# A change to a kernel

A Trainium2 kernel in raw Bass. Each change is traced through the code before it is run; then its result is given, and at the end why.

## The inputs

From the reference program:

~~~python
D_MODEL = 1024
BATCH = 1
SEQ = 512
DEPTH = 2
N_MIXERS = 2
N_RG_LAYERS = (DEPTH + 1) // 2
N_NSA_LAYERS = DEPTH // 2
RMS_EPS = 1e-6
D_FF = 4 * D_MODEL
D_RNN = D_MODEL
RG_BLOCKS = 4
RG_BLOCK_W = D_RNN // RG_BLOCKS
CONV_W = 4
RG_C = 8.0
N_HEADS = 16
HEAD_DIM = D_MODEL // N_HEADS
N_KV_GROUPS = 4
HEADS_PER_GROUP = N_HEADS // N_KV_GROUPS
CMP_LEN = 32
CMP_STRIDE = 16
CMP_RATIO = CMP_LEN // CMP_STRIDE
SLC_LEN = 64
N_SELECT = 16
WINDOW = 512
Q_BLOCK = 128
Q_COLS = N_HEADS * HEAD_DIM
KV_COLS = N_KV_GROUPS * HEAD_DIM
GATE_COLS = 3 * N_HEADS
NSA_IN_COLS = Q_COLS + 6 * KV_COLS + GATE_COLS
ALIBI_MAX = 8.0
NEG_INF = -1e30
FORCE_BONUS = 1e4
CHUNK = 64
D_FF_2 = 2816
NORM_EPS = 1e-6
A_HEADS = 4
A_QK_DIM = 64
A_V_DIM = 2 * A_QK_DIM
A_WIDTH = A_HEADS * A_V_DIM
A_COLS = 3 * A_WIDTH
B_HEAD_DIM = 64
B_WIDTH = D_MODEL - A_WIDTH
B_HEADS = B_WIDTH // B_HEAD_DIM
B_DECAY_RANK = 64
B_A_RANK = 64
B_GATE_RANK = 128
B_VRES_RANK = 32
B_LN_EPS = 64e-5
C_HEADS = 4
def setup_inputs(seed=0):
    out = dict(first_inputs(seed))
    for name, value in second_inputs(seed + 1).items():
        if name != "x":
            out[name + "_2"] = value
    return out
def setup_inputs(seed=0):
    import zlib
    import numpy as np
    out = dict(_drawn_inputs(seed))
    spreads = {}
    factors = {'rg_b_a': 34.253,
     'rg_b_x': 8.0,
     'nsa_b_gate': 8.0,
     'nsa_pe_k': 64.0,
     'nsa_pe_v': 5.154,
     'rwkv_w_up_2': 6.517}
    for name, (base, spread) in spreads.items():
        noise = np.random.default_rng([zlib.crc32(name.encode()), seed]).standard_normal(out[name].shape)
        drawn = base * np.exp(spread * noise) if base else spread * noise
        out[name] = __import__('jax').numpy.asarray(drawn.astype(out[name].dtype))
    for name, factor in factors.items():
        out[name] = (out[name] * factor).astype(out[name].dtype)
    return out
~~~

## The kernel

This version passes the check below. Parts that the changes do not touch are left out, as marked.

~~~python
from contextlib import ExitStack
import math
import concourse.bass as bass
from concourse import mybir
F32 = mybir.dt.float32
F32R = mybir.dt.float32r
ACT = mybir.ActivationFunctionType
ALU = mybir.AluOpType
AX = mybir.AxisListType
P = 128
S = 512
D = 1024
KT = D // P
QT = S // P
CH = 2048
BIG = -1e30
EPS = 1e-6
HEADS, HD, GROUPS = 16, 64, 4
CMP_LEN, CMP_STRIDE = 32, 16
NC = S // CMP_STRIDE - 1
# ... lines 21 to 25 left out
def build(nc, a, out):
    ctx = ExitStack()
    with ctx:
        def sb(name, shape, dt=F32):
            return ctx.enter_context(nc.sbuf_tensor(name, shape, dt))
        def sem(name):
            return ctx.enter_context(nc.semaphore(name))
# ... lines 33 to 52 left out
        arena = sb("arena", [P, AR])
        pbank = [ctx.enter_context(nc.psum_tensor(f"bank{i}", [P, S], F32)) for i in range(8)]
# ... lines 55 to 111 left out
        def chain(ins):
            act_chain(ins)
# ... lines 114 to 161 left out
        PLAN = [("setup",), ("norm", None, 0, PG["mix"]), ("rg",), ("norm", None, 0, PG["ffn"]), ("ffn", "f0")]
# ... lines 163 to 227 left out
        before = [0]
# ... lines 229 to 266 left out
        def act_hi(e, n, i=None, dn=0, dt=0):
            if i is None and n >= TOTAL:
                return
            e.wait_ge(loaded[n % 2], at(landed[n], i, dn * 8))
            if n >= 2:
                e.wait_ge(tiles_out, at(before[n - 1], i, dt))
            e.activation(whi[:, n % 2, :], raw[:, n % 2, :], ACT.Copy).then_inc(hi_ready, 1)
        def dve_lo(e, n, i=None, dn=0, dt=0):
# ... lines 275 to 277 left out
            e.tensor_tensor(wlo[:, n % 2, :], raw[:, n % 2, :], whi[:, n % 2, :].bitcast(F32),
                            ALU.subtract).then_inc(lo_ready, 1)
# ... lines 280 to 283 left out
        def pe_chunk(pe, n, kt, mt, hi, lo, outs, free=None, i=None, dn=0, k0=0, first=True, last=True, off=0, ready=True):
# ... lines 285 to 287 left out
            for m in range(mt):
                if free:
                    free(m)
                for k in range(kt):
                    c = off + k * mt * P + m * P
# ... lines 293 to 360 left out
        def pool_weights(e, name, g, c, n, i, dn):
# ... lines 362 to 369 left out
            e.tensor_tensor(d[:, XS3], quarter(n, 0, 0), quarter(n, 0, 1), ALU.subtract).then_inc(w_sum, 1)
# ... lines 371 to 373 left out
            e.tensor_tensor(d[:, XS2], quarter(n, 0, 1), quarter(n, 0, 0), ALU.subtract).then_inc(w_sum, 1)
            e.wait_ge(w_sum, at(4 * y + 3, i, 4 * k))
            e.tensor_tensor(d[:, XS4], quarter(n, 1, 0), d[:, XS2], ALU.subtract).then_inc(w_sum, 1)
# ... lines 377 to 385 left out
        def dve_weights_rest(e, name, g, c, n, i):
# ... lines 387 to 389 left out
            e.tensor_tensor(x_lo[:, n % 2, :, :, :], wsum[(y - seven_base[name]) % 2], x_hi[:, n % 2, :, :, :].bitcast(F32), ALU.subtract)\
# ... lines 391 to 436 left out
        def pool_tokens(e, name):
# ... lines 438 to 440 left out
            for h in range(2):
# ... lines 442 to 444 left out
                e.tensor_tensor(v[T1], b12, v[TB11], ALU.subtract).then_inc(t_sum, 1)
                e.tensor_tensor(v[T3], v[TB22], b12, ALU.subtract).then_inc(t_sum, 1)
                e.wait_ge(t_sum, 8 * z + 4 * h + 1)
                e.tensor_tensor(v[T2], v[TB22], v[T1], ALU.subtract).then_inc(t_sum, 1)
                e.wait_ge(t_sum, 8 * z + 4 * h + 3)
                e.tensor_tensor(v[T4], v[TB21], v[T2], ALU.subtract).then_inc(t_sum, 1)
# ... lines 451 to 456 left out
        def dve_tokens_rest(e, name, ks):
            z = t_no[name]
            for k in ks:
                e.wait_ge(t_hi, 4 * z + k + 1)
                e.tensor_tensor(th[:, k, :, 0, :], th_raw[:, k, :, 0, :], th[:, k, :, 1, :].bitcast(F32), ALU.subtract)\
# ... lines 462 to 499 left out
        def act_ffn(e, name):
            f, b, bs = FFN[name], ffn_base[name], swi_base[name]
            def weights(g, n, i, dn, dt):
                if seven(name, g):
                    act_weights(e, name, g, 0, n, i, dn, dt)
                else:
                    act_hi(e, n, i, dn, dt)
            def gu_seven(g, n, i, dn, dt):
# ... lines 508 to 536 left out
                if f["swiglu"]:
                    act_hi(e, n + 2, i, dn, dt)
# ... lines 539 to 559 left out
            def gu(g, n, i, dn, dt):
# ... lines 561 to 563 left out
                if f["swiglu"]:
                    if g > 0:
                        act_hi(e, n + 2, i, dn, dt)
# ... lines 567 to 584 left out
            def down(g, n, i, dn, dt):
# ... lines 586 to 589 left out
                if i is not None or g < f["groups"] - 1:
                    act_hi(e, n + 2, i, dn, dt)
# ... lines 592 to 608 left out
        def dve_ffn(e, name, stage):
# ... lines 610 to 674 left out
            def u_low(g, i, js=(0, 1)):
                for j in js:
                    e.wait_ge(uhi_done, at(2 * (b + g) + j + 1, i, 4))
                    u = 2 * (g % 2) + j
                    e.tensor_tensor(u_lo[:, u, :], tmp[:, 2 + j, :], u_hi[:, u, :].bitcast(F32),
                                    ALU.subtract).then_inc(ulo_done, 1)
# ... lines 681 to 781 left out
        def dve_lo_piece(e, stage, q):
# ... lines 783 to 787 left out
            e.tensor_tensor(piece(wlo, n, q), piece(raw, n, q), piece(whi, n, q).bitcast(F32), ALU.subtract)\
# ... lines 789 to 812 left out
        def act_norm(e, stage, chain):
# ... lines 814 to 830 left out
            elif kind == "ffn":
# ... lines 832 to 835 left out
                act_hi(e, ends[stage - 1] + 1)
            elif kind == "setup":
                e.preload_act_table_set(LOGEXP)
                e.wait_ge(setup_out, 1)
                for k in range(KT):
                    if k == 4:
                        act_hi(e, 1)
# ... lines 843 to 848 left out
            else:
# ... lines 850 to 861 left out
                act_hi(e, ends[stage - 1] + 1)
            root_first = walks_two(stage) and PLAN[stage][1] is None
            if walks_two(stage):
                act_hi(e, ends[stage - 1] + 2)
                if not root_first:
                    act_hi(e, ends[stage - 1] + 3)
# ... lines 868 to 879 left out
            if root_first and kind != "setup":
                act_hi(e, ends[stage - 1] + 3)
# ... lines 882 to 947 left out
        def lo_tile(e, stage, k):
            sec, g0 = PLAN[stage][2:4]
            e.wait_ge(n_hi, KT * norm_no[stage] + k + 1)
            e.scalar_tensor_tensor(h_lo[:, k, :], x[:, k, :], gain(sec, g0 + k), h_hi[:, k, :].bitcast(F32),
                                   ALU.mult, ALU.subtract).then_inc(n_lo, 1)
        def dve_owed_tile(e, stage, k, chain, then=None):
# ... lines 954 to 967 left out
        def dve_owed_first(e, stage):
            kind, sec, g0, scale = PLAN[stage][1]
            j, f = owed_no[stage], kind == "f"
            nsec, n0 = PLAN[stage][2:4]
# ... lines 972 to 984 left out
            def low_part(part):
                e.wait_ge(*((n_hi_a, j + 1) if part == LEFT else (n_hi, KT * norm_no[stage] + 1)))
                e.scalar_tensor_tensor(h_lo[:, 0, part], x[:, 0, part], gain(nsec, n0), h_hi[:, 0, part].bitcast(F32),
                                       ALU.mult, ALU.subtract).then_inc(n_lo_a if part == LEFT else n_lo, 1)
# ... lines 989 to 1183 left out
        def act_out(e, name):
            for c in range(3):
                if c == 0 and name == "even_out":
                    out_hi_piece(e, 3)
                else:
                    act_hi(e, where[name] + c + 2)
# ... lines 1190 to 1231 left out
        def pe_rg(pe, stage):
            n0 = where["rg_in"]
            pe_first(pe, n0, stage)
            for c in range(2, 4):
                if c == 3:
                    pe.wait_ge(n_root, norm_no[stage])
                pe_chunk(pe, n0 + c, KT, 2, h_hi, h_lo, lambda m: pbank[2 * c + m][:, :])
# ... lines 1239 to 1271 left out
        def act_rg(e, chain):
# ... lines 1273 to 1295 left out
            n0 = where["rg_in"]
# ... lines 1297 to 1304 left out
            act_hi(e, n0 + 3)
# ... lines 1306 to 1313 left out
            act_hi(e, ng)
            act_hi(e, ng + 1)
# ... lines 1316 to 1318 left out
            for i in range(8):
# ... lines 1320 to 1328 left out
                elif i == 5:
                    act_hi(e, ny)
            act_hi(e, ny + 1)
# ... lines 1332 to 1337 left out
            act_hi(e, ny + 2)
# ... lines 1339 to 1342 left out
            act_hi(e, ny + 3)
# ... lines 1344 to 1351 left out
            act_hi(e, where["rg_out"])
# ... lines 1353 to 1362 left out
            act_hi(e, where["rg_out"] + 1)
            act_out(e, "rg_out")
        def dve_rg(e, stage, chain):
            n0, ng, ny = where["rg_in"], where["rg_gates"], where["rg_y"]
            c8 = small
            def x_low(t):
                e.wait_ge(rg_xhi, t + 1)
                e.tensor_tensor(u_lo[:, 2 * (t // 2 % 2) + t % 2, :], XB[:, t, :],
                                u_hi[:, 2 * (t // 2 % 2) + t % 2, :].bitcast(F32), ALU.subtract).then_inc(rg_xlo, 1)
# ... lines 1372 to 1386 left out
            def evict(t):
                e.wait_ge(tiles_out, before[n0 + t // 2] + t % 2 + 1)
# ... lines 1389 to 1409 left out
            dve_lo(e, n0 + 3)
# ... lines 1411 to 1441 left out
            def out_low(t):
                e.wait_ge(rg_yhi, t + 1)
                e.tensor_tensor(rg_low(t), Y[:, t, :], rg_high(t).bitcast(F32), ALU.subtract).then_inc(rg_ylo, 1)
# ... lines 1445 to 1454 left out
            dve_lo(e, where["rg_out"] + 1)
            dve_out(e, "rg_out", True, stage)
        def pool_rg(e):
            for j in range(2):
                ins = e.memset(PX[:, j, 0:3], 0.0)
            ins.then_inc(rg_pool, 1)
            for t in range(8):
                e.wait_ge(rg_sig, (5, 6, 7, 8, 13, 14, 15, 16)[t])
                e.wait_ge(rg_cv, t + 1)
                e.tensor_tensor(GI[:, t, :], GI[:, t, :], XB[:, t, :], ALU.mult).then_inc(rg_pool, 1)
            for t in range(8):
                e.wait_ge(rg_pool, 1 + t + 1)
                e.wait_ge(rg_root, t + 1)
                e.tensor_tensor(GI[:, t, :], GI[:, t, :], uz[:, t, :], ALU.mult).then_inc(rg_pool, 1)
        na_ev, na_gate = sem("na_ev"), sem("na_gate")
# ... lines 1470 to 1478 stand in the diff
        o = 0
        qT = tiles(o, 8); o += 8 * S
        zc = tiles(o, 4); o += 4 * S
        ksT = tiles(o, 2); o += 2 * S
        kwT = tiles(o, 2); o += 2 * S
        vs = tiles(o, QT, 256); o += QT * 256
        vw = tiles(o, QT, 256); o += QT * 256
        vrows = arena[:, o - 2 * QT * 256:o].rearrange("p (b t n) -> p t b n", b=2, t=QT)
        gates = tiles(o, QT, 48); o += QT * 48
        gz = tiles(o, 2, NC + 1); o += 2 * (NC + 1)
        kcT = tiles(o, 2, NC + 1); o += 2 * (NC + 1)
        vcbd = tiles(o, 2, P)[0:2 * (NC + 1)]; o += 2 * P
        dist = arena[:, o:o + S]; o += S
        cdist = tiles(o, QT, NC + 1); o += QT * (NC + 1)
        gw = tiles(o, KT, 48); o += KT * 48
# ... lines 1494 to 1499 left out
        cs = arena[:, o:o + 8 * (NC + 1)].rearrange("p (h q n) -> p h q n", h=2, q=QT); o += 8 * (NC + 1)
        mt = tiles(o, QT, 2 * (NC + 1)); o += QT * 2 * (NC + 1)
        csT = arena[:, o:o + S]; o += S
        ms = csT
        cmx = arena[:, o:o + 8]; o += 8
        csum = arena[:, o:o + 8]; o += 8
# ... lines 1506 to 1515 left out
        PAIRS = HEADS // 2
        STEPS = 2 * PAIRS
        VR = 2 * (NC + 1)
        tflat = tmp[:, :, :].rearrange("p t n -> p (t n)")
        fflat = fsum[:, :, :].rearrange("p t n -> p (t n)")
        PW = 10 * P
        prob = ((fflat[:, 0:PW], fflat[:, PW:2 * PW]), (fflat[:, 2 * PW:3 * PW], tflat[:, 0:PW]))
        probT = (tflat[:, PW:2 * PW], tflat[:, 2 * PW:3 * PW])
        Q_AT = (0, P, 3 * P, 6 * P)
        K_AT = (0, 4 * P, 7 * P, 9 * P)
        GROUPS = ((0,), (1,), (2, 3))
        unit_no = {}
        for n_ in range(STEPS):
# ... lines 1529 to 1548 left out
        def pool_nsa_early(e, chain):
# ... lines 1550 to 1558 left out
            e.dma_start(gw[:, :, :], cols(nsa_in, D + 6 * 256, 48)).then_inc(small_in, 16)
            e.dma_start(bgate, a["nsa_b_gate"].rearrange("o n -> n o")).then_inc(small_in, 16)
            chain(e.iota(dist, pattern=[[1, S]], base=-3 * P, channel_multiplier=-1,
                         allow_small_or_imprecise_dtypes=True))
            chain(e.affine_select(out=dist, in_=dist, compare_op=ALU.is_ge, fill=BIG, base=3 * P,
                                  pattern=[[-1, S]], channel_multiplier=1))
            chain(e.iota(cdist[:, :, 0:NC], pattern=[[-P, QT], [CMP_STRIDE, NC]], base=CMP_LEN - 1,
                         channel_multiplier=-1, allow_small_or_imprecise_dtypes=True))
            chain(e.affine_select(out=cdist[:, :, 0:NC], in_=cdist[:, :, 0:NC], compare_op=ALU.is_ge, fill=BIG,
                                  base=1 - CMP_LEN, pattern=[[P, QT], [-CMP_STRIDE, NC]], channel_multiplier=1))
        NSA_SMALL = ((a["nsa_w1_k"], a["nsa_w2_k"], a["nsa_pe_k"]), (a["nsa_w1_v"], a["nsa_w2_v"], a["nsa_pe_v"]))
        def pool_nsa(e, stage, chain):
            e.wait_ge(n_sum, norm_no[stage])
            chain(e.memset(tmp[:, :, :], 0.0))
            for h in range(2):
                r = slice(h * HD, h * HD + HD)
# ... lines 1575 to 1581 stand in the diff
                    e.wait_ge(sc_dve, unit_no[2 * j - 3, 3, 1] + 1)
# ... lines 1583 to 1588 stand in the diff
            pe.wait_ge(small_in, SMALL_NSA)
            pe.wait_ge(na_ev, 8)
            for z in range(2):
                ins = pe.transpose(pbank[7][:, z * 32:z * 32 + 32], perow[0:CMP_LEN, z, :], ident[0:32, 0:32])
            ins.then_inc(na_pe, 1)
        def gate_product(pe):
            pe.wait_ge(na_dve, 1)
            for k in range(KT):
                gk = slice(k * 48, k * 48 + 48)
                ins = three(pe, pbank[6][0:48, :], u_hi[:, 0, gk], u_lo[:, 0, gk], h_hi[:, k, :], h_lo[:, k, :], k == 0,
                            k == KT - 1)
            ins.then_inc(na_pe, 1)
        def block_product(pe, z, bank):
            o62 = pbank[bank][:, 0:2 * NC].rearrange("p (t n) -> p t n", t=2)
            pe.wait_ge(na_dve, 2 + z)
            if z:
                pe.wait_ge(na_ev, 11)
            for l in range(CMP_LEN):
                src = (zA, zB)[l // CMP_STRIDE][z]
                ins = pe.matmul(o62, w1bd[z][:, l, :], src[:, :, l:l + CMP_STRIDE * (NC - 1) + 1:CMP_STRIDE],
# ... lines 1609 to 1626 left out
        def pe_nsa(pe, stage):
# ... lines 1628 to 1641 left out
            def scores_cmp(n):
                j = n // 2
                free_bank(unit_no[n, "c", 1])
                for q in range(QT):
                    for hd in range(2):
                        r = slice(hd * HD, hd * HD + HD)
                        ins = pe.matmul(pbank[unit_bank[unit_no[n, "c", hd]]][:, 32 * q:32 * q + NC], qT[r, j, q * P:q * P + P],
                                        kcT[r, j // 4, 0:NC], start=True, stop=True)
# ... lines 1650 to 1655 left out
            n0 = where["nsa_in"]
            t = 0
            for c in range(10):
# ... lines 1659 to 1665 left out
                if c < 2:
                    if c == 0:
                        pe_first(pe, n0, stage)
# ... lines 1669 to 1672 left out
                if c < 8:
                    pe_chunk(pe, n0 + c, KT, 2, h_hi, h_lo, lambda m: pbank[(t + m) % 8][:, :], free)
                    t += 2
                else:
                    pe_rows(pe, n0 + c, c - 8, lambda m: pbank[ROW_BANK[m]][:, :], free_row,
                            first_step if c == 9 else None)
                if c == 4:
                    blocks_turn(pe)
                elif c == 5:
                    gate_product(pe)
                    block_product(pe, 0, 7)
                elif c == 6:
                    gate_turn(pe)
                    pe.wait_ge(na_act, 4)
                    pe.matmul(pbank[0][:, 0:2 * NC].rearrange("p (t n) -> p t n", t=2), w2bd[:, 0, :],
                              gz[:, :, 0:NC], start=True, stop=True).then_inc(na_pe, 1)
                    block_product(pe, 1, 2)
                elif c == 7:
                    value_product(pe)
            def turn(n, g):
# ... lines 1693 to 1702 stand in the diff
                            if g == 0:
                                pe.wait_ge((na_scaled, nb_scaled)[hd], 4 * n + q + 1)
                            w = Q_AT[q] + k * P
                            ins = pe.transpose(pbank[3 + hd][:, c:c + P], prob[n % 2][hd][:, w:w + P], ident[:, :])
                            c += P
                    ins.then_inc(pt_pe, 1)
# ... lines 1709 to 1718 stand in the diff
                    for hd in range(2):
                        G = 2 * (j // 4) + hd
                        ins = pe.matmul(pbank[5 + j % 2][hd * HD:hd * HD + HD, k * P:S], v[:, k, G * HD:G * HD + HD],
                                        probT[hd][:, K_AT[k]:K_AT[k] + (QT - k) * P], start=n % 2 == 0 and k == 0,
# ... lines 1723 to 1729 stand in the diff
                    ins = pe.transpose(pbank[5 + (j + 1) % 2][0:VR, q * P:q * P + P], mt[:, q, :], ident[:, :])
                ins.then_inc(mt_pe, 1)
            def values_cmp(j):
                pe.wait_ge(ms_act, j + 1)
                pe.matmul(pbank[5 + j % 2][:, :], vcbd[:, j // 4, :], ms[0:VR, :], start=False, stop=False)\
                    .then_inc(cv_pe, 1)
            no = where["nsa_out"]
            def out_part(k0, k1):
                s = no % 2
                if k0 == 0:
                    pe.wait_ge(lo_ready, no + 1)
                    pe.wait_ge(sc_dve, len(unit_no))
                for k in range(k0, k1):
                    pe.wait_ge(o_lo, k + 1)
                    for m in range(2):
                        w = k * 256 + m * P
                        ins = three(pe, pbank[m][:, :], whi[:, s, w:w + P], wlo[:, s, w:w + P], rg_high(k), rg_low(k),
                                    k == 0, k == KT - 1)
                        if k == KT - 1:
                            ins.then_inc(tiles_out, 1)
            pe.wait_ge(na_proj, 4)
            for n in range(1, STEPS + 2):
# ... lines 1752 to 1767 stand in the diff
                        out_part(2 * i - 4, 2 * i - 2)
                    elif n == STEPS + 1 and i == 0:
                        out_part(4, 7)
            out_part(7, 8)
            for c in range(1, 4):
                s = (no + c) % 2
                pe.wait_ge(lo_ready, no + c + 1)
                for m in range(2):
                    for k in range(KT):
                        w = k * 256 + m * P
                        ins = three(pe, pbank[2 * c + m][:, :], whi[:, s, w:w + P], wlo[:, s, w:w + P], rg_high(k), rg_low(k),
                                    k == 0, k == KT - 1)
                    ins.then_inc(tiles_out, 1)
        def act_nsa(e, chain):
            n0 = where["nsa_in"]
            def take_block(z, bank):
                e.wait_ge(na_pe, 3 + 3 * z)
                e.activation(gz[:, :, 0:NC], pbank[bank][:, 0:2 * NC].rearrange("p (t n) -> p t n", t=2),
                             ACT.Gelu_apprx_tanh).then_inc(na_act, 1)
            def exps(n, q):
                w = slice(Q_AT[q], Q_AT[q] + (q + 1) * P)
                for hd in range(2):
                    s_ = prob[n % 2][hd][:, w]
                    e.wait_ge(sc_dve, unit_no[n, q, hd] + 1)
                    e.activation(s_, s_, ACT.Exp, bias=negm[:, n % 2, 2 * q + hd:2 * q + hd + 1], scale=-1.0,
                                 accum_out=sums[:, n % 2, 2 * q + hd:2 * q + hd + 1]).then_inc(ex_act, 1)
            def scale_a(n, q):
                part = prob[n % 2][0][:, Q_AT[q]:Q_AT[q] + (q + 1) * P]
                e.wait_ge(wq_dve, 4 * n + q + 1)
                e.activation(part, part, ACT.Copy, scale=wq[:, n % 2, 2 * q:2 * q + 1]).then_inc(na_scaled, 1)
            for c in range(10):
                if c == 9:
                    for m in range(4):
                        e.wait_ge(tiles_out, before[n0 + c] + m + 1)
# ... lines 1802 to 1808 stand in the diff
                    e.wait_ge(small_in, SMALL_NSA)
                    e.activation(u_hi[:, 0, 0:KT * 48], gw[:, :, :].rearrange("p k n -> p (k n)"), ACT.Copy)\
                        .then_inc(na_act, 1)
                elif c == 4:
                    e.wait_ge(na_pe, 1)
                    e.activation(peT[:, :, :].rearrange("p z l -> p (z l)"), pbank[7][:, 0:64], ACT.Copy).then_inc(na_act, 1)
                elif c == 5:
                    e.wait_ge(na_gate, 1)
                    e.activation(gT, gT, ACT.Sigmoid, bias=bgate).then_inc(na_act, 1)
                    take_block(0, 7)
                elif c == 6:
                    e.wait_ge(na_pe, 4)
                    e.activation(gates[:, :, :].rearrange("p q n -> p (q n)"), pbank[1][:, 0:QT * 48], ACT.Copy)\
                        .then_inc(na_act, 1)
                    take_block(1, 2)
                    e.activation(kcT[:, :, 0:NC], pbank[0][:, 0:2 * NC].rearrange("p (t n) -> p t n", t=2), ACT.Copy)\
                        .then_inc(na_act, 1)
                elif c == 7:
                    e.wait_ge(na_pe, 7)
                    for hd in range(2):
# ... lines 1829 to 1841 stand in the diff
                    e.wait_ge(cv_pe, j)
# ... lines 1843 to 1864 stand in the diff
            act_out(e, "nsa_out")
        def dve_nsa(e, stage, chain):
            n0 = where["nsa_in"]
            dst = [zc[:, j, :] for j in range(4)] + [qT[:, j, :] for j in range(8)] + [ksT[:, 0, :], ksT[:, 1, :],
                   kwT[:, 0, :], kwT[:, 1, :]]
            e.wait_ge(n_root, norm_no[stage])
            for c in range(10):
                if c < 8:
                    for t in (2 * c, 2 * c + 1):
                        e.wait_ge(tiles_out, before[n0 + c] + t % 2 + 1)
                        e.scalar_tensor_tensor(dst[t], pbank[t % 8][:, :], HD ** -0.5 if 4 <= t < 12 else 1.0, rstd[:, :],
                                               ALU.mult, ALU.mult).then_inc(na_ev, 1)
                if 1 < c < 9:
                    dve_lo(e, n0 + c + 2)
                if c == 3:
                    e.wait_ge(na_act, 1)
                    e.tensor_tensor(u_lo[:, 0, 0:KT * 48], gw[:, :, :].rearrange("p k n -> p (k n)"),
                                    u_hi[:, 0, 0:KT * 48].bitcast(F32), ALU.subtract).then_inc(na_dve, 1)
                elif c == 4:
                    e.wait_ge(na_ev, 4)
                    e.wait_ge(na_act, 2)
                    for z in range(2):
                        for half, z_dst in ((0, zA[z]), (1, zB[z])):
                            for t in range(2):
                                pos = peT[:, z, half * CMP_STRIDE:(half + 1) * CMP_STRIDE].unsqueeze(1)
                                ins = e.tensor_tensor(z_dst[:, t, :].rearrange("p (n l) -> p n l", l=CMP_STRIDE),
                                                      zc[:, 2 * z + t, :].rearrange("p (n l) -> p n l", l=CMP_STRIDE),
                                                      pos.broadcast_to([P, S // CMP_STRIDE, CMP_STRIDE]), ALU.add)
                        ins.then_inc(na_dve, 1)
                elif c == 5:
                    e.wait_ge(na_pe, 2)
                    e.tensor_tensor(gT, pbank[6][0:48, :], rstd[0:48, :], ALU.mult).then_inc(na_gate, 1)
            def masked(n, q):
                nk = (q + 1) * P
                if q == 0:
                    e.wait_ge(bias_pool, n // 2 + 1)
                    if n >= 2:
                        e.wait_ge(pt_pe, 6 * n - 6)
                for hd in range(2):
                    v = unit_no[n, q, hd]
                    e.wait_ge(sc_pe, v + 1)
                    e.tensor_tensor_reduce(prob[n % 2][hd][:, Q_AT[q]:Q_AT[q] + nk], pbank[unit_bank[v]][:, 0:nk],
# ... lines 1907 to 1912 stand in the diff
                    e.scalar_tensor_tensor(cs[:, hd, :, 0:NC], cdist[:, :, 0:NC], slope_of(head_of(n, hd)),
                                           pbank[unit_bank[v]][:, 0:P].rearrange("p (q n) -> p q n", q=QT)[:, :, 0:NC],
                                           ALU.mult, ALU.add).then_inc(sc_dve, 1)
            def shift_cmp(n):
# ... lines 1917 to 1940 stand in the diff
                chain(e.reciprocal(w, sums[:, n % 2, 2 * q:2 * q + 2]))
                e.scalar_tensor_tensor(w, w, 1e30, gates_of(n, 1 + n % 2)[:, q, :], ALU.min, ALU.mult).then_inc(wq_dve, 1)
            def scale_b(n, q):
                part = prob[n % 2][1][:, Q_AT[q]:Q_AT[q] + (q + 1) * P]
                e.wait_ge(wq_dve, 4 * n + q + 1)
                e.tensor_scalar(part, part, wq[:, n % 2, 2 * q + 1:2 * q + 2], None, ALU.mult).then_inc(nb_scaled, 1)
            def take_turned(n, g):
                nw = sum(QT - k for k in GROUPS[g]) * P
                e.wait_ge(pt_pe, 6 * n + 2 * g + 2)
                if n:
                    e.wait_ge(pv_pe, 3 * n - 3 + g + 1)
                c = K_AT[GROUPS[g][0]]
                e.tensor_copy(probT[1][:, c:c + nw], pbank[4][:, 0:nw]).then_inc(pb_dve, 1)
            for n in range(STEPS + 2):
                if n == STEPS + 1:
                    dve_lo(e, n0 + 11)
# ... lines 1957 to 1978 stand in the diff
                        e.tensor_tensor(rg_low(j), pbank[5 + j % 2][:, :], rg_high(j).bitcast(F32), ALU.subtract)\
                            .then_inc(o_lo, 1)
            dve_out(e, "nsa_out", True, stage)
        class Steps:
            def __init__(self, name, names):
                self.sem, self.names, self.n = sem(name), names, 0
                self.index = {s: i for i, s in enumerate(names)}
            def done(self, ins, s):
                assert self.names[self.n % len(self.names)] == s, (s, self.names[self.n % len(self.names)])
                self.n += 1
                ins.then_inc(self.sem, 1)
            def wait(self, e, s, turn=0):
                e.wait_ge(self.sem, turn * len(self.names) + self.index[s] + 1)
        A_H = 4
        ev_q, ev_b, ev_mul = sem("ev_q"), sem("ev_b"), sem("ev_mul")
# ... lines 1994 to 2032 left out
        def pool_even_early(e, chain):
            e.dma_start(lamv, a["diff_lam_2"].rearrange("a l d -> a (l d)").broadcast_to([P, 4 * HD]))\
# ... lines 2035 to 2038 left out
            chain(e.tensor_tensor(ddist, dbias[0], ddist, ALU.subtract))
            chain(e.memset(ddist[0:RCH, S - RCH:S], BIG))
# ... lines 2041 to 2043 left out
        def pool_even(e, chain):
# ... lines 2045 to 2062 left out
            for j in range(5, 0, -1):
                chain(e.tensor_tensor(lmask[:, j, :], lmask[:, j, :], lmask[:, j - 1, :], ALU.subtract))
            chain(e.tensor_tensor(lmask[:, 0, :], lmask[:, 0, :], ident[:, :], ALU.subtract))
# ... lines 2066 to 2082 left out
        def pe_even(pe, stage):
            n0 = where["even_a"]
            t = 0
            for c in range(6):
# ... lines 2087 to 2091 left out
                if c < 2:
                    if c == 0:
                        pe_first(pe, n0, stage)
# ... lines 2095 to 2098 left out
                if c < 4:
                    pe_chunk(pe, n0 + c, KT, 2, h_hi, h_lo, lambda m: pbank[(t + m) % 8][:, :], free)
                    t += 2
                else:
                    pe_rows(pe, n0 + c, c - 4, lambda m: pbank[m][:, :], free)
# ... lines 2104 to 2139 left out
            def values(u):
                h, q = u // QT, u % QT
                pe.wait_ge(dtr_act, u + 1)
                if u:
                    pe.wait_ge(dcb_act, u)
                for k in range(q + 1):
                    ins = pe.matmul(pbank[6][:, q * P:q * P + P], turned_d(u)[:, k * P:k * P + P],
                                    va[:, k, h * P:h * P + P], start=k == 0, stop=k == q)
                ins.then_inc(dpv_pe, 1)
            for s_ in range(DUNITS + 3):
# ... lines 2150 to 2155 left out
                if s_ >= 3:
                    values(s_ - 3)
# ... lines 2158 to 2182 left out
        def act_even(e, chain):
            n0 = where["even_a"]
            for c in range(6):
                if c == 5:
                    for m in range(4):
                        e.wait_ge(tiles_out, before[n0 + c] + m + 1)
                        e.activation(va[:, m, :], pbank[m][:, :], ACT.Copy, scale=rstat[:, QT + m:QT + m + 1])\
                            .then_inc(ev_proj, 1)
                if c > 1:
                    act_hi(e, n0 + c + 2)
# ... lines 2193 to 2203 left out
            def take_turned(u):
                nk = (u % QT + 1) * P
                e.wait_ge(dtr_pe, u + 1)
                if u >= 2:
                    e.wait_ge(dpv_pe, u - 1)
                e.activation(turned_d(u)[:, 0:nk], pbank[(2, 7)[u % 2]][:, 0:nk], ACT.Copy).then_inc(dtr_act, 1)
# ... lines 2210 to 2222 left out
            for s in range(DUNITS + 3):
# ... lines 2224 to 2233 left out
                if 2 <= s < DUNITS + 2:
                    take_turned(s - 2)
                if s >= 3:
                    take_values(s - 3)
                if s and s % 4 == 0:
                    act_hi(e, n1 + s // 4 + 1)
# ... lines 2240 to 2244 left out
            act_hi(e, n1 + 6)
# ... lines 2246 to 2263 left out
        def dve_even(e, stage, chain):
            n0 = where["even_a"]
# ... lines 2266 to 2274 left out
            for c in range(6):
                if c < 4:
                    for t in (2 * c, 2 * c + 1):
                        e.wait_ge(tiles_out, before[n0 + c] + t % 2 + 1)
                        e.scalar_tensor_tensor(dst[t], pbank[t][:, :], HD ** -0.5 if t < 4 else 1.0, rstd[:, :],
                                               ALU.mult, ALU.mult).then_inc(ev_q, 1)
                if c > 1:
                    dve_lo(e, n0 + c + 2)
            e.wait_ge(ev_act, 1)
            chain(e.tensor_tensor(lams[:, 4:5], lams[:, 3:4], lams[:, 2:3], ALU.subtract))
# ... lines 2285 to 2287 left out
            def masked(u):
# ... lines 2289 to 2294 left out
                for m in range(2):
                    ins = e.tensor_tensor_reduce(prob_d(u, m)[:, 0:nk], pbank[m][:, 0:nk], dbias[h][:, S - nk:S], -1.0, -BIG,
# ... lines 2297 to 2335 left out
            for q in range(QT):
                rows = xrows[:, q, 0:A_H * P].rearrange("p (h n) -> p h n", h=A_H)
                e.tensor_tensor(rows, rows, dss.rearrange("p (h q) -> p q h", q=QT)[:, q].unsqueeze(2)
                                .broadcast_to([P, A_H, P]), MUL).then_inc(do_dve, 1)
# ... lines 2340 to 2400 left out
        def flat(m):
            return m.rearrange("p j n -> p (j n)")
        def wide(m, n=QT):
            return m.unsqueeze(1).broadcast_to([P, n, HD])
# ... lines 2405 to 2596 left out
        def out_lo_piece(e, q):
# ... lines 2598 to 2602 left out
            e.tensor_tensor(piece(wlo, n, q), piece(raw, n, q), piece(whi, n, q).bitcast(F32), ALU.subtract)\
# ... lines 2604 to 2715 left out
        def act_tok(e, p):
            fr_pe.wait(e, "t_bh", p)
            fr_act.done(e.activation(flat(tokB), pbank[2][:, :], ACT.Copy), "tokB")
            fr_pe.wait(e, "t_kh", p)
            fr_act.done(e.activation(flat(tokK), pbank[3][:, :], ACT.Copy), "tokK")
# ... lines 2721 to 2728 left out
        def rwkv_act(e):
# ... lines 2730 to 2732 left out
            for p in range(4):
                for l in LEV:
                    for h in HH:
                        bk_pe.wait(e, f"U{l}{h}", p)
                        bk_act.done(e.activation(flat(Um[h]), pbank[2 * h][:, 0:4 * HD], ACT.Copy), f"U{l}{h}")
                    if p == 3 and l in (1, 3):
                        act_hi(e, where["even_out"] + l // 2)
# ... lines 2740 to 2749 left out
                bk_act.done(e.activation(flat(PM[0]), pbank[0][:, :], ACT.Copy), "P0")
# ... lines 2751 to 2800 left out
        def do_fr(e, ins, name, p, chain=True):
# ... lines 2802 to 2804 left out
        def do_bk(e, ins, name, p, chain=True):
# ... lines 2806 to 2822 left out
        def dve_front_4(e, p):
            do_fr(e, e.tensor_tensor(wcp, wc, wlw, ALU.subtract), "cp", p, False)
            fr_act.wait(e, "aa", p)
            do_fr(e, e.tensor_scalar(wkp, waa, 1.0, vec_of(3, p), ALU.subtract, MUL), "ka", p)
# ... lines 2827 to 2835 left out
        def dve_decayed(e, p, name):
            dst, src, made = {"bh": (bh, be, "be"), "kh": (kh, kt_, "kt")}[name]
            fr_dve.wait(e, made, p)
            do_fr(e, e.tensor_tensor(dst.rearrange("p (c t) -> p c t", t=RCH), src.rearrange("p (c t) -> p c t", t=RCH),
                                     ends_of(ec).broadcast_to([P, 8, RCH]), MUL), name, p, False)
        def dve_rkr(e, p):
            do_fr(e, e.scalar_tensor_tensor(wsq, zs[:, p, :], vec_of(4, p), wkp, MUL, MUL), "rkr", p)
        def dve_rt(e, p):
            do_fr(e, e.tensor_tensor(rt_of(p), zs[:, p, :], ec, MUL), "rt", p, False)
            do_fr(e, e.tensor_copy(ecl[:, p % 2, :].unsqueeze(2), ends_of(ec)), "ecl", p, False)
        def dve_tok(e, p, name):
            src, dst, b = (("t_al", tokA, 0), ("t_v", tokV, 4))[name == "tokV"]
            fr_pe.wait(e, src, p)
            do_fr(e, e.tensor_copy(flat(dst), pbank[b][:, :]), name, p, False)
# ... lines 2850 to 2863 left out
        def dve_low(e, k):
            src = fsum[:, 2 * k + 1, :] if k < 4 else zs[:, k - 4, :]
            e.wait_ge(oh_act, k + 1)
            e.tensor_tensor(h_lo[:, k, :], src, h_hi[:, k, :].bitcast(F32), ALU.subtract).then_inc(oh_dve, 1)
# ... lines 2868 to 2880 left out
        def rwkv_dve(e):
# ... lines 2882 to 2888 left out
            for p in range(4):
# ... lines 2890 to 2911 left out
                do_bk(e, e.tensor_copy(flat(PM[1]), pbank[1][:, :]), "P1", p, False)
# ... lines 2913 to 2989 left out
        def pool_odd_early(e, chain):
# ... lines 2991 to 2993 left out
            chain(e.tensor_tensor(rdist, rk[:, 0, :], rdist, ALU.subtract))
# ... lines 2995 to 3078 left out
        def act_odd(e, chain):
# ... lines 3080 to 3082 left out
            for h in range(C_H):
# ... lines 3084 to 3086 left out
                act_hi(e, vg[0] + 2)
# ... lines 3088 to 3091 left out
                act_hi(e, vg[1] + 2)
                for t in range(4):
                    if t % 2 == 0:
                        act_hi(e, vg[2 + t // 2] + 2)
# ... lines 3096 to 3106 left out
                if h < C_H - 1:
                    act_hi(e, qk[0] + 2)
# ... lines 3109 to 3114 left out
                if h < C_H - 1:
                    act_hi(e, qk[1] + 2)
                act_hi(e, wo[0] + 2)
                if h < C_H - 1:
                    act_hi(e, wo[1] + 2)
                e.drain().then_inc(od_act, 1)
        def dve_odd(e, stage, chain):
# ... lines 3122 to 3135 left out
            def low_y(h, t):
                e.wait_ge(od_act, C_H + 10 * h + 2 * t + 1)
                e.tensor_tensor(u_lo[:, t, :], ry[:, t, :], u_hi[:, t, :].bitcast(F32), ALU.subtract).then_inc(od_dve, 1)
# ... lines 3139 to 3143 left out
            for h in range(C_H):
# ... lines 3145 to 3147 left out
                for m in range(QT):
                    e.wait_ge(od_v, 4 * h + m + 1)
                    e.scalar_tensor_tensor(rv_lo[:, m, :], pbank[4 + m][:, :], rstat[:, QT + m:QT + m + 1],
                                           rv_hi[:, m, :].bitcast(F32), MUL, ALU.subtract).then_inc(od_vl, 1)
# ... lines 3152 to 3156 left out
                for k in range(QT):
                    e.wait_ge(od_ph, 4 * h + k + 1)
                    w = slice(0, S - k * P)
                    e.tensor_tensor(rp_lo[:, k, w], rp[:, k, w], rp_hi[:, k, w].bitcast(F32), ALU.subtract).then_inc(od_pl, 1)
# ... lines 3161 to 3234 left out
        def _(act):
            chain = Chain(act, act_step)
            act_params(act)
            act_hi(act, 0)
# ... lines 3239 to 3322 left out
~~~

## The check

Each version is built for the chip and then run in the instruction-level simulator with its race detector on. The run must end, and the outputs must be finite and agree with the reference within bounds. A version can fail by a data race, a semaphore race, a deadlock, NaN or inf, wrong values, a read of memory that it has not written, or a refusal by the build. The simulator fills memory that was never written with NaN and refuses most reads of bytes that still belong to an earlier tile.

## Change 1, to the kernel above

~~~diff
--- before.py
+++ after.py
@@ -1470,9 +1470,9 @@
         na_proj, na_act, na_dve, na_pool, na_pe = (sem("na_proj"), sem("na_act"), sem("na_dve"), sem("na_pool"),
                                                    sem("na_pe"))
         sc_pe, sc_dve, ex_act, pt_pe = sem("sc_pe"), sem("sc_dve"), sem("ex_act"), sem("pt_pe")
-        pa_act, pb_dve, pb_act, pv_pe = sem("pa_act"), sem("pb_dve"), sem("pb_act"), sem("pv_pe")
-        mt_dve, mt_pe, ms_act, cv_pe = sem("mt_dve"), sem("mt_pe"), sem("ms_act"), sem("cv_pe")
-        cx_dve, cx_act = sem("cx_dve"), sem("cx_act")
+        pa_act, pb_dve, pv_pe = sem("pa_act"), sem("pb_dve"), sem("pv_pe")
+        mt_pool, mt_pe, ms_act, cv_pe = sem("mt_pool"), sem("mt_pe"), sem("ms_act"), sem("cv_pe")
+        cx_dve, cx_pool, cx_act, cq_dve = sem("cx_dve"), sem("cx_pool"), sem("cx_act"), sem("cq_dve")
         wq_dve, na_scaled, nb_scaled = sem("wq_dve"), sem("na_scaled"), sem("nb_scaled")
         o_hi, o_lo = sem("o_hi"), sem("o_lo")
         bias_pool = sem("bias_pool")
@@ -1575,7 +1575,7 @@
                 e.dma_start(w1bd[1][r, :, r], NSA_SMALL[1][0][0].rearrange("(l d) e -> d l e", d=HD)).then_inc(small_in, 16)
             e.memset(mt[:, :, :], 0.0)
             chain(e.memset(gz[:, :, NC:NC + 1], 0.0))
-            for j in range(PAIRS):
+            def biases(j):
                 if j == 1:
                     e.wait_ge(na_dve, 3)
                 if j >= 2:
@@ -1583,6 +1583,21 @@
                 for hd in range(2):
                     ins = e.tensor_scalar(bias_h[j % 2][:, hd, :], dist, slope_of(head_of(2 * j, hd)), None, ALU.mult)
                 ins.then_inc(bias_pool, 1)
+            biases(0)
+            biases(1)
+            flat = cs.rearrange("p h q n -> p (h q) n")[:, :, 0:NC]
+            for j in range(PAIRS):
+                e.wait_ge(cx_dve, j + 1)
+                e.tensor_tensor(flat, flat, cmx.unsqueeze(2).broadcast_to([P, 8, NC]), ALU.subtract).then_inc(cx_pool, 1)
+                e.wait_ge(cq_dve, j + 1)
+                if j:
+                    e.wait_ge(mt_pe, j)
+                for hd in range(2):
+                    ins = e.tensor_tensor(mt[:, :, 32 * hd:32 * hd + NC], cs[:, hd, :, 0:NC],
+                                          csum[:, 4 * hd:4 * hd + 4].unsqueeze(2).broadcast_to([P, QT, NC]), ALU.mult)
+                ins.then_inc(mt_pool, 1)
+                if j + 2 < PAIRS:
+                    biases(j + 2)
         SMALL_NSA = 16 * 14
         ROW_BANK = (6, 7, 4, 5)
         def blocks_turn(pe):
@@ -1693,10 +1708,8 @@
                 for hd in range(2):
                     if hd == 0:
                         pe.wait_ge(pa_act, 3 * n + g)
-                    elif g == 0:
-                        pe.wait_ge(pb_act, n)
                     else:
-                        pe.wait_ge(pb_dve, 2 * n + g)
+                        pe.wait_ge(pb_dve, 3 * n + g)
                     c = 0
                     for k in GROUPS[g]:
                         for q in range(k, QT):
@@ -1709,10 +1722,7 @@
             def values(n, g):
                 j, v = n // 2, (vs, vw)[n % 2]
                 pe.wait_ge(pa_act, 3 * n + g + 1)
-                if g < 2:
-                    pe.wait_ge(pb_dve, 2 * n + g + 1)
-                else:
-                    pe.wait_ge(pb_act, n + 1)
+                pe.wait_ge(pb_dve, 3 * n + g + 1)
                 if g == 0 and n % 2 == 0 and j:
                     pe.wait_ge(ms_act, j)
                 for k in GROUPS[g]:
@@ -1723,7 +1733,7 @@
                                         stop=n % 2 == 1 and k == QT - 1)
                 ins.then_inc(pv_pe, 1)
             def turn_small(j):
-                pe.wait_ge(mt_dve, j + 1)
+                pe.wait_ge(mt_pool, j + 1)
                 if j:
                     pe.wait_ge(o_lo, j)
                 for q in range(QT):
@@ -1752,16 +1762,16 @@
                 for i in range(QT):
                     if n < STEPS:
                         scores(n, i)
-                    if i == 0 and n >= 2:
-                        if n % 2 == 0:
-                            turn_small(n // 2 - 1)
+                    if i == 1 and n % 2 == 0:
+                        turn_small(n // 2 - 1)
+                    if n >= 2 and i == (1 if n <= STEPS else 0):
                         values(n - 2, 2)
                     if i and 1 <= n <= STEPS:
                         turn(n - 1, i - 1)
+                        if i >= 2:
+                            values(n - 1, i - 2)
                         if i == 2 and n % 2 == 0:
                             values_cmp(n // 2 - 1)
-                        if i >= 2:
-                            values(n - 1, i - 2)
                     if i == 3 and (n, "c", 0) in unit_no:
                         scores_cmp(n)
                     if n == STEPS and i >= 2:
@@ -1802,7 +1812,9 @@
                         e.activation(vrows[:, m], pbank[ROW_BANK[m]][:, :].rearrange("p (b n) -> p b n", b=2), ACT.Copy,
                                      scale=rstat[:, QT + m:QT + m + 1]).then_inc(na_proj, 1)
                         exps(0, m)
-                        scale_a(0, m)
+                        if m:
+                            scale_a(0, m - 1)
+                    scale_a(0, 3)
                 if 1 < c < 9:
                     act_hi(e, n0 + c + 2)
                 if c == 2:
@@ -1829,13 +1841,13 @@
                         e.activation(vcbd[32 * hd:32 * hd + 32, :, :].rearrange("p t n -> p (t n)"),
                                      pbank[4 + hd][32 * hd:32 * hd + 32, 0:2 * P], ACT.Copy).then_inc(na_act, 1)
                     e.preload_act_table_set("exp_and_others")
-            def take_turned(n, g, hd, done_):
+            def take_turned(n, g):
                 nw = sum(QT - k for k in GROUPS[g]) * P
-                e.wait_ge(pt_pe, 6 * n + 2 * g + hd + 1)
+                e.wait_ge(pt_pe, 6 * n + 2 * g + 1)
                 if n:
                     e.wait_ge(pv_pe, 3 * n - 3 + g + 1)
                 c = K_AT[GROUPS[g][0]]
-                e.activation(probT[hd][:, c:c + nw], pbank[3 + hd][:, 0:nw], ACT.Copy).then_inc(done_, 1)
+                e.activation(probT[0][:, c:c + nw], pbank[3][:, 0:nw], ACT.Copy).then_inc(pa_act, 1)
             def take_small(j):
                 e.wait_ge(mt_pe, j + 1)
                 if j:
@@ -1843,22 +1855,25 @@
                 e.activation(ms[0:VR, :], pbank[5 + (j + 1) % 2][0:VR, :], ACT.Copy).then_inc(ms_act, 1)
             for n in range(1, STEPS + 2):
                 for i in range(QT):
+                    if i in (1, 2) and n <= STEPS:
+                        take_turned(n - 1, i - 1)
                     if n < STEPS:
                         exps(n, i)
-                    if i == 0 and n % 2 and n < STEPS:
-                        e.wait_ge(cx_dve, n // 2 + 1)
+                    if i == 3 and n <= STEPS:
+                        take_turned(n - 1, 2)
+                        if n == STEPS:
+                            act_hi(e, n0 + 11)
+                    if i and n < STEPS:
+                        if i < 3:
+                            scale_a(n, i - 1)
+                        if i >= 2:
+                            scale_a(n, i)
+                    if i == 1 and n % 2 == 0:
+                        take_small(n // 2 - 1)
+                    if i == 1 and n % 2 and n < STEPS:
+                        e.wait_ge(cx_pool, n // 2 + 1)
                         e.activation(cs[:, :, :, 0:NC], cs[:, :, :, 0:NC], ACT.Exp).then_inc(cx_act, 1)
-                    if i and 1 <= n <= STEPS:
-                        take_turned(n - 1, i - 1, 0, pa_act)
-                        if i == 3:
-                            take_turned(n - 1, 2, 1, pb_act)
-                            if n == STEPS:
-                                act_hi(e, n0 + 11)
-                    if n < STEPS:
-                        scale_a(n, i)
-                    if i == 0 and n % 2 == 0:
-                        take_small(n // 2 - 1)
-                    if i == 2 and n >= 3 and n % 2:
+                    if i == 1 and n >= 3 and n % 2:
                         j = (n - 3) // 2
                         e.wait_ge(pv_pe, 6 * j + 6)
                         e.activation(rg_high(j), pbank[5 + j % 2][:, :], ACT.Copy).then_inc(o_hi, 1)
@@ -1907,6 +1922,8 @@
                                            bias_h[n // 2 % 2][:, hd, S - nk:S], -1.0, -BIG, ALU.add, ALU.min,
                                            negm[:, n % 2, 2 * q + hd:2 * q + hd + 1]).then_inc(sc_dve, 1)
             def masked_cmp(n):
+                if n:
+                    e.wait_ge(mt_pool, n // 2)
                 for hd in range(2):
                     v = unit_no[n, "c", hd]
                     e.wait_ge(sc_pe, v + 1)
@@ -1917,24 +1934,17 @@
                 flat = cs.rearrange("p h q n -> p (h q) n")[:, :, 0:NC]
                 e.wait_ge(sc_dve, unit_no[n, "c", 1] + 1)
                 chain(e.tensor_reduce(cmx, flat, AX.X, ALU.max))
-                chain(e.tensor_scalar(cmx, cmx, BIG * 1e-10, None, ALU.max))
-                e.tensor_tensor(flat, flat, cmx.unsqueeze(2).broadcast_to([P, 8, NC]), ALU.subtract).then_inc(cx_dve, 1)
+                e.tensor_scalar(cmx, cmx, BIG * 1e-10, None, ALU.max).then_inc(cx_dve, 1)
             def gates_of(n, b):
                 c = 3 * head_of(n, 0) + b
                 return gates[:, :, c:c + 13:12]
             def weigh_cmp(n):
                 e.wait_ge(cx_act, n // 2 + 1)
                 chain(e.tensor_reduce(csum, cs.rearrange("p h q n -> p (h q) n")[:, :, 0:NC], AX.X, ALU.add))
-                chain(e.tensor_scalar(csum, csum, 1e-30, None, ALU.max))
                 chain(e.reciprocal(csum, csum))
                 cq = csum.rearrange("p (h q) -> p h q", h=2)
-                chain(e.tensor_tensor(cq, cq, gates_of(n, 0).rearrange("p q h -> p h q"), ALU.mult))
-                if n:
-                    e.wait_ge(mt_pe, n // 2)
-                for hd in range(2):
-                    ins = e.tensor_tensor(mt[:, :, 32 * hd:32 * hd + NC], cs[:, hd, :, 0:NC],
-                                          cq[:, hd].unsqueeze(2).broadcast_to([P, QT, NC]), ALU.mult)
-                ins.then_inc(mt_dve, 1)
+                e.scalar_tensor_tensor(cq, cq, 1e30, gates_of(n, 0).rearrange("p q h -> p h q"), ALU.min, ALU.mult)\
+                    .then_inc(cq_dve, 1)
             def weigh(n, q):
                 w = wq[:, n % 2, 2 * q:2 * q + 2]
                 e.wait_ge(ex_act, 8 * n + 2 * q + 2)
@@ -1957,22 +1967,27 @@
                 for i in range(QT):
                     if n < STEPS:
                         masked(n, i)
-                        if i == 3:
+                    if i in (1, 2) and 1 <= n <= STEPS:
+                        take_turned(n - 1, i - 1)
+                    if i in (1, 2) and n < STEPS:
+                        weigh(n, i - 1)
+                        scale_b(n, i - 1)
+                    if i == 2 and n < STEPS:
+                        if n % 2:
+                            weigh_cmp(n - 1)
+                        weigh(n, 2)
+                    if i == 3:
+                        if n < STEPS:
                             scale_b(n, 2)
+                        if 1 <= n <= STEPS:
+                            take_turned(n - 1, 2)
+                        if n < STEPS:
                             if (n, "c", 0) in unit_no:
                                 masked_cmp(n)
                             weigh(n, 3)
                             scale_b(n, 3)
                             if (n, "c", 0) in unit_no:
                                 shift_cmp(n)
-                    if i in (1, 2) and 1 <= n <= STEPS:
-                        if i == 1 and n % 2:
-                            weigh_cmp(n - 1)
-                        take_turned(n - 1, i - 1)
-                    if i < 3 and n < STEPS:
-                        weigh(n, i)
-                        if i < 2:
-                            scale_b(n, i)
                     if i == 3 and n >= 3 and n % 2:
                         j = (n - 3) // 2
                         e.wait_ge(o_hi, j + 1)
~~~

### Trace

1. Hunks in order.
 - Semaphores: `pb_act`, `mt_dve` go; `mt_pool`, `cx_pool`, `cq_dve` come (one more in total).
 - `pool_nsa`: the bias loop becomes `biases(j)`. Pool gains the subtraction on `cs` and the product into `mt`.
 - `turn`, `values`: the wait on bank 4 / `probT[1]` becomes `pb_dve` at 3 per step.
 - `turn_small`: waits `mt_pool`.
 - PE loop: `turn_small` and `values(n-2,2)` move to i = 1; `values_cmp` goes after `values(n-1,0)`.
 - ACT: `scale_a` is delayed; `take_turned` handles only bank 3; the `cs` exp, `take_small` and `rg_high` move to i = 1.
 - DVE: `masked_cmp` waits `mt_pool`; `shift_cmp` stops at `cmx`; `weigh_cmp` stops at `csum`, with a min after the reciprocal; loop order changes.

2. Counts of `pb_dve`. DVE `take_turned(n,g)` now runs for g = 0, 1 (i = 1, 2) and g = 2 (i = 3) of step n+1: three increments per n, in order. `turn(n,g)` waits 3n+g, so bank 4's previous content was copied; `values(n,g)` waits 3n+g+1. For n = 0, g = 0 these are 0 and 1; for n = 15, g = 2, 47 and 48. ACT's `pa_act` has the same numbers. Each take waits its own `pt_pe`: 6n+2g+1 for ACT and 6n+2g+2 for DVE. One engine increments each semaphore, so no wait can be met by a foreign increment.

3. `na_scaled` and `nb_scaled`. ACT in chunk 9: exps 0, exps 1, scale 0, exps 2, scale 1, exps 3, scale 2, scale 3. In step n: i = 1 scales 0, i = 2 scales 1 and 2, i = 3 scales 3. DVE: weigh 0, scale 0 (i = 1); weigh 1, scale 1, weigh 2 (i = 2); scale 2, weigh 3, scale 3 (i = 3). Both series run 0..3, so 4n+q+1 names the right tile. ACT's `scale_a(n,2)` follows `exps(n,2)`, which is what `weigh(n,2)` waits for: no cycle.

4. Is `cs` ordered through three engines? For pair j: DVE `masked_cmp(2j)` writes it; `cx_dve` = j+1 follows the cmx clamp; Pool waits it, subtracts, `cx_pool` = j+1; ACT waits and exponentiates, `cx_act` = j+1; DVE sums, `cq_dve` = j+1; Pool waits that and reads `cs` and `csum`. Pool's read sees ACT's write because DVE waited on ACT before `cq_dve`. The next overwrite, `masked_cmp(2j+2)`, waits `mt_pool` ≥ j+1. That wait also protects `cmx` and `csum`. Closed.

5. `mt`. Pool clears it, then writes columns 0:31 and 32:63 of 64; columns 31 and 63 stay zero. The clear is unchained, and the skill's GPSIMD page warns that consecutive Pool instructions are no barrier between cores; here each core rewrites its own partitions, and DVE's `bias_pool` wait precedes `cx_dve`. Before pair j > 0 Pool waits `mt_pe` ≥ j, after `turn_small(j-1)` read it. PE waits `mt_pool` ≥ j+1. All operands are SBUF, so the ban on Pool touching PSUM is not met. Shapes: [P,4,31] with `csum[:,4hd:4hd+4]`, and [P,8,31] with `cmx`; both agree.

6. Can Pool's serial loop deadlock on the biases? `biases(j+2)` waits for `masked(2j+1,3)`, at DVE step 2j+1, i = 3, after `weigh_cmp(2j)` at i = 2. It is first needed at `masked(2j+4,0)`, `bias_pool` ≥ j+3. Between, Pool next needs `cx_dve` ≥ j+2, from step 2j+2, i = 3. `masked_cmp(2j+2)` needs only mt of pair j, issued before those biases. Trip j = 0: `biases(0)`, `biases(1)` come first, so `masked(0,0)` and `masked(2,0)` are served. Last: j = 5 makes `biases(7)`; j = 6, 7 make none. No cycle.

7. PE, ACT and DVE at middle step n = 6. PE i = 1: scores, `turn_small(2)` (needs `mt_pool` 3, from step 5, and `o_lo` 2, from step 5), `values(4,2)` (takes at step 5, i = 3), `turn(5,0)` (scales of step 5). ACT i = 1 takes that turn, then exps 1, scale 0, `take_small(2)`. DVE i = 1 takes its half, then weigh 0. PE i = 2 turns `(5,1)`, does `values(5,0)` after both takes, then `values_cmp(2)` after `ms_act` 3. ACT's `take_small` needs only the PE i = 1 work and `cv_pe` 2. At i = 3 DVE takes `(5,2)` before `masked_cmp(6)`; PE issues `turn(5,2)` before `scores_cmp(6)`. No cycle.

8. Odd step n = 7. PE i = 1 does `values(5,2)`, making `pv_pe` 18; ACT i = 1 waits `cx_pool` 4 (DVE step 6), then `pv_pe` 6·2+6 = 18 for `rg_high(2)`. DVE's `weigh_cmp(6)` at i = 2 waits `cx_act` 4, already issued at ACT i = 1. The `o_lo` subtraction waits `o_hi`, so the two reads of the bank do not collide.

9. PSUM accumulation. Pair j opens bank 5+j%2 at `values(2j,0)`; all later matmuls, `values_cmp(j)` included, use start False, and the last is `values(2j+1,2)`. `turn_small(j)` clears bits in the other bank. The pair j+1 opening there waits `ms_act` ≥ j+1. Value order (n-2,2) then (n-1,0) keeps `pv_pe` = 3n+g+1.

10. Last trips. n = 16: `turn_small(7)`, `values(14,2)`, turns and values of 15; n = 17, i = 0: `values(15,2)` brings `pv_pe` to 48, before `out_part(4,7)`; ACT's `rg_high(7)` waits 48. `out_part(4,7)` needs `o_lo` 7, from step 15. Closed.

11. Buffer reuse: `masked(n,0)` waits `pt_pe` 6n-6, so `prob` and, through the scale waits, `wq` of step n-2 are free. `probT` takes wait `pv_pe` 3n-3+g+1.

12. Does dropping the clamp of `csum` yield inf? For q = 0 and p < 31 every compressed key is masked: `cdist` is -1e30 and cmx is clamped to -1e20. With any positive slope of ordinary size exp gives 0, the sum is 0, and the reciprocal is presumably inf. `ALU.min` with 1e30 then gives 1e30 times the gate, the same value as the old 1/1e-30 path; the product with cs = 0 is 0. No NaN arises, since inf is never multiplied. The check as stated asks for finite outputs; a trap on an intermediate inf would break this, and the Trainium skill does not say what reciprocal gives at 0.

13. Weighing. Semaphore counts, buffer reuse and issue orders close. The riskiest new access is Pool's read of `cs` against the next `masked_cmp`, closed by `e.wait_ge(mt_pool, n // 2)`. The one doubt left is the transient inf in `csum`, clipped by the next instruction. The forecast is a pass.

Verdict before the run: it passes the check (chance of passing: 73 in 100).

### Result

The version produced NaN or inf.

~~~text
NonfiniteError: arena has 62 nonfinite elements, 6.0546875%
~~~

## Trying a fix

Step 12 found this: the 62 nonfinite `arena` elements are q = 0, p < 31, two heads (2 × 31) in the [128, 8] `csum`, 62/1024 = 6.0546875%. The later `ALU.min` cannot undo a nonfinite output already written; the sum needs its clamp before `reciprocal`.

~~~diff
--- before.py
+++ after.py
@@ -1942,4 +1942,5 @@
                 e.wait_ge(cx_act, n // 2 + 1)
                 chain(e.tensor_reduce(csum, cs.rearrange("p h q n -> p (h q) n")[:, :, 0:NC], AX.X, ALU.add))
+                chain(e.tensor_scalar(csum, csum, 1e-30, None, ALU.max))
                 chain(e.reciprocal(csum, csum))
                 cq = csum.rearrange("p (h q) -> p h q", h=2)
~~~

With every sum at least 1e-30 the reciprocal stays near 1e30 and finite, and the product with zero `cs` is 0, as in the passing kernel. The added instruction is chained between two chained ones, so `cq_dve` and `mt_pool` keep their counts. The remaining risk is a later fault hidden by this early stop, such as the new Pool accesses or reordered turns; the traced waits close those. Chance of passing: 90 in 100.

The patched version passed the check.

The pass confirms that the unclamped sum was the fault; the patched version was not run on a chip. The patch cures it: no reciprocal of 0 is taken. It gives up one part of the change, the removal of the clamp from the Vector engine's chain, and leaves `ALU.min` in `weigh_cmp` without work of note. The other hunks passed together, none alone. `weigh` needs no mending, since its `sums` hold an unmasked key.

## Why change 1 failed

The rule that decides is that floating-point values which a later arithmetic instruction reads must be finite on the way, as well as the outputs. It comes from the message and from the check's "NaN or inf". Before the change, `chain(e.tensor_scalar(csum, csum, 1e-30, None, ALU.max))` kept the reciprocal at about 1e30 or less.

If a chip's `reciprocal` gives +inf at 0, `ALU.min` clips it and the product is the same finite one, so only the checker would object (not run).

The trace in hindsight. Step 12 worked out the zero sum and the inf, then closed the point wrongly with "The check as stated asks for finite outputs". The check also lists "NaN or inf" among the ways to fail, without limiting it to the outputs.

The step relied on `ALU.min` in the following `scalar_tensor_tensor`. The printed code shows that `reciprocal(csum, csum)` is a separate instruction with its own written output. Step 13 then left this as a remaining doubt, although by step 12's own arithmetic the zero sum arises on every pair and on any schedule.

The removed clamp stood immediately before the reciprocal in the diff, and its purpose was this zero. The other counts, such as `pv_pe` 18 and `o_lo` 7, hold on a recount, and the patched version passed with them.

To carry over. When a change moves a clamp from before a reciprocal to after it, work out whether the input can be exactly 0, and count the reciprocal's own stored output as a value that this check inspects. The same goes for any other instruction whose stored result can be NaN or inf and is read by the next instruction, even if that one clips it.
